# A change to a kernel

A Trainium2 kernel in Tile. Each change is traced through the code before it is run; then its result is given, and at the end why.

## The inputs

From the reference program:

~~~python
D_MODEL = 1024
BATCH = 1
SEQ = 256
DEPTH = 2
CTX_LEN = 256
GRID_W = 64
EPS = 1e-6
NEG = -1e30
LB_FLOOR = 1e-30
ML_HEADS = 4
ML_HD = 96
ML_W = ML_HEADS * ML_HD
ML_CHUNK = 64
M_INIT = -1e30
HG_HEADS = 4
HG_DV = 64
HG_DK = 128
HG_W = HG_HEADS * HG_DV
HG_FW = HG_HEADS * HG_DK
HG_CHUNK = 32
DA_HEADS = 4
DA_HD = 48
DA_VD = 2 * DA_HD
DA_W = DA_HEADS * DA_VD
Q_BLOCK = 128
ROPE_BASE = 10000.0
D_MIX = ML_W + HG_W + DA_W
D_FF = ((8 * D_MODEL + 3 * 256 - 1) // (3 * 256)) * 256
IN_SIZES = (ML_W, ML_W, ML_W, ML_W, 2 * ML_HEADS, 2 * ML_HEADS,
            HG_FW, 2 * HG_FW, HG_W, HG_W,
            2 * DA_HEADS * DA_HD, 2 * DA_HEADS * DA_HD, DA_W)
D_IN = sum(IN_SIZES)
kernel_name = 'hybrid_mlstm_hgrn2_diffattn_dit_block'
_drawn_inputs = setup_inputs
def setup_inputs(seed: int = 0) -> dict:
    key = jax.random.key(seed)
    ks = jax.random.split(key, 24)
    f32 = jnp.float32
    L = DEPTH
    D = D_MODEL
    def nrm(k, shape, s):
        return s * jax.random.normal(k, shape, f32)
    return {
        'x': nrm(ks[0], (BATCH, SEQ, D), 1.0),
        'c': nrm(ks[1], (BATCH, D), 1.0),
        'ctx': nrm(ks[2], (BATCH, CTX_LEN, D), 1.0),
        'c_ctx': nrm(ks[3], (D,), 1.0),
        'w_ada': nrm(ks[4], (L, D, 6 * D), 0.5 * D ** -0.5),
        'b_ada': nrm(ks[5], (L, 6 * D), 0.02),
        'g_pre_mix': 1.0 + nrm(ks[6], (L, D), 0.1),
        'g_post_mix': 1.0 + nrm(ks[7], (L, D), 0.1),
        'g_pre_ffn': 1.0 + nrm(ks[8], (L, D), 0.1),
        'g_post_ffn': 1.0 + nrm(ks[9], (L, D), 0.1),
        'w_in': nrm(ks[10], (L, D, D_IN), D ** -0.5),
        'b_in': nrm(ks[11], (L, D_IN), 0.02),
        'w_out': nrm(ks[12], (L, D_MIX, D), D_MIX ** -0.5),
        'ml_f_bias': jnp.linspace(3.0, 6.0, 2 * ML_HEADS, dtype=f32)[None] + nrm(ks[13], (L, 2 * ML_HEADS), 0.1),
        'ml_norm': 1.0 + nrm(ks[14], (L, ML_W), 0.1),
        'hg_lb': nrm(ks[15], (L, 2 * HG_FW), 1.0),
        'hg_norm': 1.0 + nrm(ks[16], (L, HG_W), 0.1),
        'da_lambda': nrm(ks[17], (L, 4, DA_HD), 0.1),
        'da_norm': 1.0 + nrm(ks[18], (L, DA_VD), 0.1),
        'w_ffn_gate': nrm(ks[19], (L, D, D_FF), D ** -0.5),
        'w_ffn_up': nrm(ks[20], (L, D, D_FF), D ** -0.5),
        'w_ffn_down': nrm(ks[21], (L, D_FF, D), D_FF ** -0.5),
    }
def setup_inputs(seed=0):
    import zlib
    import numpy as np
    out = dict(_drawn_inputs(seed))
    spreads = {}
    factors = {}
    for name, (base, spread) in spreads.items():
        noise = np.random.default_rng([zlib.crc32(name.encode()), seed]).standard_normal(out[name].shape)
        drawn = base * np.exp(spread * noise) if base else spread * noise
        out[name] = jnp.asarray(drawn.astype(out[name].dtype))
    for name, factor in factors.items():
        out[name] = (out[name] * factor).astype(out[name].dtype)
    return out
~~~

## The kernel

This version passes the check below. Parts that the changes do not touch are left out, as marked.

~~~python
import math
from contextlib import ExitStack
import numpy as np
import concourse.bass as bass
import concourse.tile as tile
from concourse import mybir
from concourse.masks import make_identity
from concourse._compat import with_exitstack
F32 = mybir.dt.float32
F32R = mybir.dt.float32r
U8 = mybir.dt.uint8
BF16 = mybir.dt.bfloat16
AF = mybir.ActivationFunctionType
ALU = mybir.AluOpType
AX = mybir.AxisListType
P = 128
D = 1024
KD = D // P
DEPTH = 2
EPS = 1e-6
NEG = -1e30
FLOOR = 1e-30
DFF = 2816
ML_H, ML_D = 4, 96
HG_H, HG_V = 4, 64
DA_H, DA_D, DA_V = 4, 48, 96
GRID_W = 64
O_MLQ, O_MLV, O_MLO, O_MLI = 0, 768, 1152, 1536
O_HGQ, O_HGF, O_HGV = 1552, 2064, 3088
O_DAQ, O_DAV = 3600, 4368
C_U, C_L, C_J, C_COS, C_SIN, C_N = 0, 128, 256, 384, 432, 480
LEVELS = (1, 2, 4, 8, 16, 32, 64)
SMALL = 5
def const_table():
# ... lines 35 to 40 left out
    row = np.repeat(np.arange(n // GRID_W), GRID_W).astype(np.float32)
    col = np.tile(np.arange(GRID_W), n // GRID_W).astype(np.float32)
# ... lines 43 to 49 left out
def mask_table():
    s, t = np.arange(P)[:, None], np.arange(P)[None, :]
    m = [((s % 32) // (2 * lv) == t // (2 * lv)) & ((s % 32) // lv != t // lv) for lv in LEVELS[:SMALL]]
    return np.concatenate([x[:, :32] for x in m], axis=1).astype(np.float32)
def vap(base, off, dims):
    return bass.AP(tensor=base.tensor, offset=base.offset + off,
                   ap=[list(base.ap[0])] + [list(d) for d in dims])
WSP = 2
PK = 7
NPT = 2
NMM = 4
HP1, AHEAD, CHAIN = 20, 2000, 4000
WARM = (7, 0, 10, 0, 2, 4, 6, 3)
NAH = 2
KPOOL = (0, 1, 0, 0, 0, 0, 0)
def lockstep(*gens):
    gens = list(gens)
    while gens:
        for g in list(gens):
            try:
                next(g)
            except StopIteration:
                gens.remove(g)
@with_exitstack
def dit_block(ctx: ExitStack, tc: tile.TileContext, x, c, ctx_in, c_ctx, w_ada, b_ada, g_pre_mix,
# ... lines 75 to 77 left out
    V, S, G, PE, SY = nc.vector, nc.scalar, nc.gpsimd, nc.tensor, nc.sync
    pool = lambda name, bufs=1, **kw: ctx.enter_context(tc.tile_pool(name=name, bufs=bufs, **kw))
# ... lines 80 to 82 left out
    hp = pool("hp")
    yp = pool("yp")
    wp = pool("wp")
    sm = pool("sm", 2)
# ... lines 87 to 93 left out
    def nm(s):
        uid[0] += 1
        return f"{s}_{uid[0]}"
    def pst(shape, mm=False):
        if mm:
            return psm.tile(shape, F32, tag="mm", name=nm("mm"))
        return psx.tile(shape, F32, tag="mx", name=nm("mx"))
    r128 = lambda a: a.rearrange("(k p) -> k p", p=P)
    early = ExitStack()
    ep = early.enter_context(tc.tile_pool(name="early", bufs=1, reuse_waits="tile"))
    rowA = ep.tile([40, P], F32, tag="rows", name="rowA")
    aw0 = ep.tile([P, KD, 2, P], F32, tag="aw", name=nm("aw"), bufs=4)
    def load_aw(aw, k, i):
        SY.dma_start(out=aw[:, :, i, :], in_=w_ada[0, :, i * D + k * P:i * D + (k + 1) * P].rearrange("(k p) n -> p k n", p=P))
# ... lines 108 to 112 left out
    R = [None] * 4
    def load_rows():
        for t in range(4):
            R[t] = res.tile([P, D], F32, tag=f"R{t}", name=nm("R"))
            SY.dma_start(out=R[t], in_=(ctx_in if t < 2 else x)[0, (t % 2) * P:(t % 2 + 1) * P, :])
    load_rows()
    ident = const.tile([P, P], F32, tag="ident", name="ident")
    make_identity(nc, ident)
    acc0 = [pst([P, 512], mm=i < NMM) for i in range(4)]
    def warm(n):
        for _ in range(n):
            PE.matmul(acc0[3][:, :P], lhsT=ident, rhs=ident, start=True, stop=True, skip_group_check=True)
    warm(WARM[0])
    with tc.high_priority(offset=AHEAD):
# ... lines 127 to 129 left out
        cc = const.tile([P, 40], F32, tag="cc", name="cc")
        V.tensor_copy(cc, prow[:, 0:40])
        sig = const.tile([P, 16], F32, tag="sig", name="sig")
        S.activation(sig, cc[:, 0:16], AF.Sigmoid)
        csil = const.tile([P, KD, 32], F32, tag="csil", name="csil")
# ... lines 135 to 137 left out
    esel = const.tile([P, 2, 32], F32, tag="esel", name="esel")
# ... lines 139 to 141 left out
    mhalf = const.tile([P, 16], F32, tag="mhalf", name="mhalf")
    V.memset(mhalf, -0.5)
    adaC, ggd = {}, {}
    ADA_COLS = ((0, D), (2 * D,), (3 * D, 4 * D), (5 * D,))
    def ada_group(l, g, place):
# ... lines 147 to 149 left out
        ba = par.tile([P, 512], F32, tag="ba", name=nm("ba"))
# ... lines 151 to 155 left out
        def load(i, k):
            raw = wp.tile([P, D], F32, tag="araw", name=nm("araw"), bufs=2)
            SY.dma_start(out=raw, in_=w_ada[l, k * P:(k + 1) * P, c01[i]:c01[i] + D])
            return raw
# ... lines 160 to 174 left out
        ps = psa.tile([P, 512], F32, tag="ada", name=nm("ada"))
# ... lines 176 to 180 left out
        if g % 2:
            gp = par.tile([64, 512], F32, tag="gp", name=nm("gp"))
# ... lines 183 to 186 left out
            gd = drp.tile([2, D], F32, tag=f"gd{l}{g}", name=nm("gd"))
# ... lines 188 to 190 left out
        else:
# ... lines 192 to 194 left out
            cm = par.tile([P, 4, 4, 2], F32, tag=f"adaC{g}", name=nm("adaC"))
# ... lines 196 to 200 left out
    def ada_step():
        pace[0] += 1
        if pending and pace[0] % pace[1] == 0:
            try:
                next(pending[0])
            except StopIteration:
                pending.pop(0)
                ada_step_now()
    def ada_step_now():
        if pending:
            try:
                next(pending[0])
            except StopIteration:
                pending.pop(0)
                ada_step_now()
    def ada_flush():
        while pending:
            ada_step_now()
    def wload(srcs, hold=None, eng=None):
        tot = sum(src.shape[1] for src in srcs)
        dims = [P, 4, 256] if tot <= 256 else [P, 2, 512]
        raw = wp.tile(dims, F32, tag="wraw", name=nm("wraw"), bufs=3)
        if hold is not None:
            hi, lo = hold
        else:
            hi = wp.tile(dims, F32R, tag="whi", name=nm("whi"), bufs=2)
            lo = wp.tile(dims, F32R, tag="wlo", name=nm("wlo"), bufs=2)
        n = 0
        for src in srcs:
            nk, w = src.shape[0] // P, src.shape[1]
            SY.dma_start(out=raw[:, :nk, n:n + w], in_=src.rearrange("(k p) n -> p k n", p=P))
            n += w
        with tc.high_priority(offset=AHEAD):
            S.copy(hi[:, :nk, :n], raw[:, :nk, :n])
            (eng or V).tensor_tensor(lo[:, :nk, :n], raw[:, :nk, :n], hi[:, :nk, :n], op=ALU.subtract)
        return hi, lo
    def mm(ps, lhs, rhs, first, last):
        PE.matmul(ps, lhsT=lhs, rhs=rhs, start=first, stop=last, skip_group_check=True)
    def upper(ps, blk, act, t, first):
        hi, _, ks = blk
        for kk, k in enumerate(ks):
            mm(ps, act(0, k, t), hi[:, kk], first and kk == 0, False)
            mm(ps, act(1, k, t), hi[:, kk], False, False)
    def lower(ps, blk, act, t, last):
        _, lo, ks = blk
        for kk, k in enumerate(ks):
            mm(ps, act(0, k, t), lo[:, kk], False, last and k == ks[-1])
    def blocks_of(srcs, holds=None):
        k0 = 0
        for si, pieces in enumerate(srcs):
            nk, n = pieces[0].shape[0] // P, sum(p.shape[-1] for p in pieces)
            hi, lo = wload(pieces, holds and holds[si])
            yield hi[:, :, :n], lo[:, :, :n], range(k0, k0 + nk)
            k0 += nk
    def gemm_tm(srcs, act, tiles, evac, pre=None):
        n = sum(p.shape[-1] for p in srcs[0])
        tiles = list(tiles)
        wide = n > 256
        bank = lambda t: t if wide else t // 2
        banks = {b: pst([P, 512] if wide else [P, 2, 256], mm=True) for b in sorted({bank(t) for t in tiles})}
        dst = lambda t: banks[t][:, :n] if wide else banks[bank(t)][:, t % 2, :n]
        new = lambda t: wide or t - 1 not in tiles or t % 2 == 0
        for si, blk in enumerate(blocks_of(srcs)):
            end = si == len(srcs) - 1
            if pre is not None and end:
                pre()
            if wide and end:
                for t in tiles:
                    upper(dst(t), blk, act, t, si == 0)
                    lower(dst(t), blk, act, t, True)
                    evac([t], dst(t))
            else:
                for t in tiles:
                    upper(dst(t), blk, act, t, si == 0 and new(t))
                for t in tiles:
                    lower(dst(t), blk, act, t, end)
            ada_step()
        if not wide:
            for tb, b in banks.items():
                tt = [t for t in tiles if bank(t) == tb]
                evac(tt, b[:, tt[0] % 2:tt[-1] % 2 + 1, :n])
    def gemm_bt(cols, act, tiles, evac):
        blks = [list(blocks_of(srcs, holds)) for srcs, holds in cols]
        for t in tiles:
            for ci, bl in enumerate(blks):
                ps = pst([P, 512], mm=True)
                for blk in bl:
                    upper(ps, blk, act, t, blk is bl[0])
                for blk in bl:
                    lower(ps, blk, act, t, blk is bl[-1])
                evac(ci, t, ps)
    def gemm_cm(srcs, t0, t1, evac):
        n = srcs[0][0].shape[-1]
        banks = [pst([P, 512], mm=True) for _ in range(n // P)]
        k0 = 0
        for si, pieces in enumerate(srcs):
            nk = pieces[0].shape[0] // P
            hi, lo = wload(pieces)
            end = si == len(srcs) - 1
            for cb, b in enumerate(banks):
                for kk in range(nk):
                    w = hi[:, kk, cb * P:(cb + 1) * P]
                    mm(b[:, :t1 - t0], w, hT[0][:, k0 + kk, t0:t1], si == 0 and kk == 0, False)
                    mm(b[:, :t1 - t0], w, hT[1][:, k0 + kk, t0:t1], False, False)
            for cb, b in enumerate(banks):
                for kk in range(nk):
                    mm(b[:, :t1 - t0], lo[:, kk, cb * P:(cb + 1) * P], hT[0][:, k0 + kk, t0:t1], False, end and kk == nk - 1)
            k0 += nk
            ada_step()
        for cb, b in enumerate(banks):
            evac(cb, b[:, :t1 - t0])
    def w_src(w, c0, n):
        return [[w[kh * 512:(kh + 1) * 512, c0:c0 + n]] for kh in range(2)]
    def mod_cols(l, which):
        cm = adaC[l, 2 * which]
        gk = "gpm" if which == 0 else "gpf"
        gsrc = cols[:, pos[gk, l]:pos[gk, l] + 8]
        u = par.tile([P, 2, KD], F32, tag=f"u{which}", name=nm("u"))
        for r in range(2):
            V.scalar_tensor_tensor(
                out=u[:, r, :].rearrange("p (j c) -> p j c", j=2),
                in0=cm[:, :, 2:4, r].rearrange("p c j -> p j c"), scalar=1.0,
                in1=gsrc.rearrange("p (j c) -> p j c", j=2),
                op0=ALU.add, op1=ALU.mult)
        return (lambda r, k: u[:, r, k:k + 1]), (lambda r, k: cm[:, k % 4, k // 4, r:r + 1])
    def rstd(ss, n, width):
        o = sm.tile([P, 4], F32, tag="rstd", name=nm("rstd"), bufs=8)
        G.tensor_scalar(o[:, :width], ss, 1.0 / n, EPS, ALU.mult, ALU.add)
        G.tensor_tensor(o[:, :width], o[:, :width], mhalf[:, :width], op=ALU.pow)
        return o[:, :width]
    hT = [hp.tile([P, KD, 512], F32R, tag=f"hT{i}", name=f"hT{i}") for i in range(2)]
    hact = lambda i, k, t: hT[i][:, k, t * P:(t + 1) * P]
    def norm_rows(t, xn):
        ss = sm.tile([P, 1], F32, tag="ss", name=nm("ss"), bufs=4)
        S.activation(xn, R[t], AF.Square, accum_out=ss)
        rs = rstd(ss, D, 1)
        V.tensor_scalar_mul(xn, R[t], rs)
        return xn
    def norm_scr(p_, tag, bufs=1):
        a = p_.tile([P, 4, 768], F32, tag=tag, name=nm("nsc"), bufs=bufs)
        return vap(a, 0, [[D, 2], [1, D]]), vap(a, 2 * D, [[512, 2], [256, 2], [1, 256]])
    def norm_T(u, s, hf, scr, xs=None, ahead=True):
        r = 1 if hf == 0 else 0
        xn, hs = scr
# ... lines 345 to 348 left out
        for i in range(2):
            for kp in range(nah):
                for kk in range(2):
                    PE.transpose(pts[kp][:, kk, i, :], xs[i][:, (2 * kp + kk) * P:(2 * kp + kk + 1) * P], ident)
        for kp in range(KD // 2):
            if kp < nah:
                pt = pts[kp]
            else:
                pt = pst([P, 2, 2, P])
                for kk in range(2):
                    for i in range(2):
                        PE.transpose(pt[:, kk, i, :], xs[i][:, (2 * kp + kk) * P:(2 * kp + kk + 1) * P], ident)
            h = hs[:, kp % 2]
            for kk in range(2):
                k = 2 * kp + kk
                src = pt[:, kk].rearrange("p a b -> p (a b)")
                if kk == 0:
                    S.activation(h[:, kk], src, AF.Identity, bias=s(r, k), scale=u(r, k))
                else:
                    V.tensor_scalar(h[:, kk], src, u(r, k), s(r, k), ALU.mult, ALU.add)
            sl = slice(hf * 256, hf * 256 + 256)
            S.copy(hT[0][:, 2 * kp:2 * kp + 2, sl], h)
            V.tensor_sub(hT[1][:, 2 * kp:2 * kp + 2, sl], h, hT[0][:, 2 * kp:2 * kp + 2, sl])
    def post_norm(t, Z, zss, out=None):
        s1 = sm.tile([P, 1], F32, tag="ss", name=nm("ss"), bufs=4)
        V.tensor_scalar(zss, zss, 1.0 / D, EPS, ALU.mult, ALU.add, accum_out=s1)
        rs = sm.tile([P, 1], F32, tag="rstd", name=nm("rstd"), bufs=8)
        G.tensor_tensor(rs, s1, mhalf[:, :1], op=ALU.pow)
        for c_ in (slice(0, D),) if out is None else (slice(0, D // 2), slice(D // 2, D)):
            V.scalar_tensor_tensor(out=R[t][:, c_], in0=Z[:, c_], scalar=rs, in1=R[t][:, c_], op0=ALU.mult, op1=ALU.add)
            if out is not None:
                SY.dma_start(out=out[0, (t - 2) * P:(t - 1) * P, c_], in_=R[t][:, c_])
    def gate_rows(l, which, r, p_):
        t = p_.tile([P, D], F32, tag=f"gg{r}", name=nm("gg"))
        G.dma_start(out=t, in_=ggd[l, which][r].partition_broadcast(P))
        return t
# ... lines 385 to 387 left out
    b1 = const.tile([P, KD], F32, tag="b1", name="b1")
    V.tensor_scalar_add(b1, cc[:, 32:40], 1.0)
    ars, w0s = {}, {}
    def first_mod(k):
        aw = aw0
        if k > 0:
            aw = ep.tile([P, KD, 2, P], F32, tag="aw", name=nm("aw"), bufs=4)
# ... lines 395 to 398 left out
        ps = psa.tile([P, 256], F32, tag="ada", name=nm("ada"))
        for i in range(2):
            for j in range(4):
                PE.matmul(ps[32 * j:32 * j + 32, :], lhsT=csil[:, 2 * j + i, :],
                          rhs=aw[:, 2 * j + i].rearrange("p a b -> p (a b)"), start=i == 0, stop=i == 1, skip_group_check=True)
        ars[k] = ep.tile([P, 2, P], F32, tag="ar", name=nm("ar"), bufs=2)
        with tc.high_priority(offset=AHEAD):
            V.tensor_copy(ars[k], ps.rearrange("p (a b) -> p a b", a=2))
    def first_norm(k):
# ... lines 408 to 412 left out
        us = ep.tile([P, 3, 2], F32, tag="us", name=nm("us"), bufs=4)
        V.reduce_sum(us[:, 0:2], vap(pt, 0, [[P, 2], [1, 2], [32, 4]]), axis=AX.X)
        V.tensor_scalar(us[:, 2], us[:, 1], b1[:, k:k + 1], cc[:, 16 + k:17 + k], ALU.add, ALU.mult)
        V.tensor_scalar_add(us[:, 0], us[:, 0], cc[:, 24 + k:25 + k])
# ... lines 417 to 421 left out
        h = ep.tile([P, 4, P], F32, tag="h0", name=nm("h0"), bufs=2)
# ... lines 423 to 428 left out
    def first_product(k):
        hi, lo = (w[:, k % 2, :N0] for w in w0s[k // 2])
        if k == 0:
            warm(WARM[7])
        for t in range(4):
            mm(acc0[t][:, :N0], hact(0, k, t), hi, k == 0, False)
            mm(acc0[t][:, :N0], hact(0, k, t), lo, False, False)
        for t in range(4):
            mm(acc0[t][:, :N0], hact(1, k, t), hi, False, k == KD - 1)
    for k in range(KD + 2):
        if k < KD:
            first_mod(k)
        if k == PK:
            b0_first = vap(stg.tile([P, 4, 768], F32, tag="qk", name=nm("b0")), 0, [[1, 512]])
# ... lines 443 to 446 left out
            rows = ep.tile([P, P], F32, tag="prow", name="rows")
# ... lines 448 to 455 left out
            ct = const.tile([P, C_N], F32, tag="ct", name="ct")
            SY.dma_start(out=ct, in_=ctab)
            lmask = const.tile([P, 32 * SMALL], U8, tag="lmask", name="lmask")
            lmf = ep.tile([P, 32 * SMALL], F32, tag="lmf", name="lmf")
            SY.dma_start(out=lmf, in_=mtab)
        if k == 0:
            xn = ep.tile([P, 4, D], F32, tag="xn", name="xn")
# ... lines 463 to 472 left out
    cols = const.tile([P, P], F32, tag="cols", name="cols")
    V.tensor_copy(cols, prow)
    col = lambda key, i=0: cols[:, pos[key] + i:pos[key] + i + 1]
    ones = const.tile([P, P], F32, tag="ones", name="ones")
    G.memset(ones, 1.0)
    ident2 = const.tile([P, 64], F32R, tag="ident2", name="ident2")
    V.tensor_tensor(ident2, ident[:, 0:64], ident[:, 64:128], op=ALU.add)
    Um, Lm, Jm = (ct[:, o:o + P] for o in (C_U, C_L, C_J))
    lbt = const.tile([P, 8, 8], F32, tag="lbt", name="lbt")
# ... lines 482 to 494 left out
    for l in range(DEPTH):
        full = l == 0
# ... lines 497 to 500 left out
        if full:
            turn = [0]
            def place0(kinds):
                turn[0] ^= 2
                return {r: res.tile([P, D], F32, tag=f"R{turn[0] + r}", name=nm("acc")) for r in kinds}
            pending += [ada_group(0, g, place0) for g in (1, 2)]
        mst = ExitStack()
        Y = {t: yp.tile([P, D], F32, tag=f"Y{t}", name=nm("Y")) for t in qt}
        mix = mst.enter_context(tc.tile_pool(name=f"mix{l}", bufs=1, reuse_waits="tile"))
        class Bias:
            def __init__(self, parts, p_=None):
                self.parts, self.row, self.pool = parts, None, p_
            def load(self):
                if self.row is None:
                    if self.pool is None:
                        self.row = mix.tile([P, 256], F32, tag="brow", name=nm("brow"), bufs=2)
                    else:
                        self.row = self.pool.tile([P, 512], F32, tag="brow", name=nm("brow"))
                    o = 0
                    for p in self.parts:
                        SY.dma_start(out=self.row[:, o:o + p.shape[-1]], in_=p.partition_broadcast(P))
                        o += p.shape[-1]
            def __getitem__(self, sl):
                return self.row[sl]
            def over(self, a, b, n):
                return self.row[:, a:b].unsqueeze(1).to_broadcast([P, n, b - a])
        def head_norm(src, tiles, d, y0, gain, act):
            n = len(tiles)
            sq = mix.tile([P, 4, ML_D], F32, tag="hsq", name=nm("hsq"), bufs=1)[:, :n, :d]
            ss = sm.tile([P, 4], F32, tag="hss", name=nm("hss"), bufs=4)
            if act:
                for i in range(n):
                    S.activation(sq[:, i], src[:, i], AF.Square, accum_out=ss[:, i:i + 1])
            else:
                V.tensor_mul(sq, src, src)
                V.reduce_sum(ss[:, :n], sq, axis=AX.X)
            rs = rstd(ss[:, :n], d, n)
            for i, t in enumerate(tiles):
                yv = Y[t][:, y0:y0 + d]
                V.scalar_tensor_tensor(out=yv, in0=src[:, i], scalar=rs[:, i:i + 1], in1=yv if gain is None else gain,
                                       op0=ALU.mult, op1=ALU.mult)
        Vda = mix.tile([P, 4, 384], F32, tag="Vda", name=nm("Vda"))
        Vml = mix.tile([P, 4, ML_H, ML_D + 1], F32, tag="Vml", name=nm("Vml"))
        G.memset(Vml[:, :, :, ML_D:ML_D + 1], 1.0)
        gt = mix.tile([P, 4, 16], F32, tag="gt", name=nm("gt"))
        Fs = mix.tile([P, 4, 2, 4], F32, tag="Fs", name=nm("Fs"))
        gpd = mix.tile([P, 4, 2, 32], F32, tag="gpd", name=nm("gpd"))
        Mr = mix.tile([64, 512], F32, tag="Mr", name=nm("Mr"))
        Mp = mix.tile([P, 512], F32R, tag="Mp", name=nm("Mp"))
        en = mix.tile([P, 4, 2, 4], F32, tag="en", name=nm("en"))
        hst = ExitStack()
        hg = hst.enter_context(tc.tile_pool(name=f"hg{l}", bufs=1, reuse_waits="tile"))
        Vhg = hg.tile([P, 4, 256], F32, tag="Vhg", name=nm("Vhg"))
# ... lines 554 to 556 left out
        def b0_load():
            if l > 0:
                b0.load()
            G.tensor_tensor(b0[:, 136:144], b0[:, 136:144], b0[:, 400:408], op=ALU.add)
        def ev_first(tt, ps):
            for dst, c0, n in ((Vda[:, tt[0], 256:384], 0, 128), (gt[:, tt[0], :], 128, 16), (Vhg[:, tt[0], :], 144, 256)):
                V.tensor_tensor(dst, ps[:, c0:c0 + n], b0[:, c0:c0 + n], op=ALU.add)
# ... lines 564 to 572 left out
        def ml_gates():
            lf = hg.tile([P, 4, 8], F32, tag="lf", name=nm("lf"))
            tmp = hg.tile([P, 4, 8], F32, tag="lft", name=nm("lft"))
# ... lines 576 to 580 left out
            ls = hg.tile([P, 4, 8], F32, tag="ls", name=nm("ls"))
# ... lines 582 to 600 left out
            cma = hg.tile([64, 512], F32, tag="cma", name=nm("cma"))
            cmb = hg.tile([64, 512], F32, tag="cmb", name=nm("cmb"))
# ... lines 603 to 614 left out
        Ohg = hg.tile([P, 4, 256], F32, tag="Ohg", name=nm("Ohg"))
        Fh, Kh, Qh = {}, {}, {}
        nbf = const.tile([P, 8], F32, tag=f"nbf{l}", name=f"nbf{l}")
        G.tensor_scalar(nbf, cols[:, pos["bqf", l] + 4:pos["bqf", l] + 12], -1.0, 0.0, ALU.mult, ALU.add)
        def hg_proj(hpair):
            for dd in range(2):
                def ev_f(cb, ps, dd=dd):
                    h = 2 * hpair + cb
                    if dd == 0:
                        Fh[h] = hg.tile([P, 2, 512], F32, tag="Fh", name=nm("Fh"), bufs=2)
                        Kh[h] = hg.tile([P, 2, 512], F32, tag="Kh", name=nm("Kh"), bufs=2)
# ... lines 626 to 635 left out
            def ev_q(cb, ps):
                h = 2 * hpair + cb
                Qh[h] = hg.tile([P, 512], F32, tag="Qraw", name=nm("Qraw"), bufs=2)
                S.activation(Qh[h][:, q0:], ps, AF.Sigmoid, bias=col(("bqf", l), h))
                V.scalar_tensor_tensor(out=Qh[h][:, q0:], in0=ps, scalar=col(("bqf", l), h), in1=Qh[h][:, q0:],
                                       op0=ALU.add, op1=ALU.mult)
            gemm_cm(w_src(w_in[l], O_HGQ + hpair * 256, 256), q0, 512, ev_q)
        nt = len(qt)
        def hg_mix(h):
            F_, K_, q_ = Fh[h], Kh[h], Qh[h]
            Q = hg.tile([P, 2, 512], F32, tag="Qd", name=nm("Qd"), bufs=2)
            ks = hg.tile([P, 512], F32, tag="Ck", name=nm("ksum"), bufs=2)
            att = hg.tile([P, 4, P], F32, tag="att", name=nm("att"), bufs=2)
            V.tensor_tensor(ks[:, q0:], K_[:, 0, q0:], K_[:, 1, q0:], op=ALU.add)
            atd = hg.tile([P, 4, 32], F32, tag="atd", name=nm("atd"), bufs=2)
# ... lines 651 to 659 left out
            T = F_
            for li, m in enumerate(LEVELS):
                n = 512 // m
                C = hg.tile([P, 512], F32, tag="Ck", name=nm("Ck"), bufs=2)
# ... lines 664 to 696 left out
                T2 = hg.tile([P, 2, n // 2], F32, tag=f"T{li % 2}{h % 2}", name=nm("T"))
                V.tensor_tensor(T2, vap(T, 0, [[n, 2], [2, n // 2]]), vap(T, 1, [[n, 2], [2, n // 2]]), op=ALU.mult)
                T = T2
                yield
            odd = h % 2
            att2 = hg.tile([P, 512], F32, tag="Ck" if odd else "att2", name=nm("att2"), bufs=1 + odd).rearrange("p (a b) -> p a b", a=4)
# ... lines 703 to 715 left out
            att3 = hg.tile([P, 512], F32, tag="Ck" if odd else "att3", name=nm("att3"), bufs=1 + odd).rearrange("p (a b) -> p a b", a=2)
# ... lines 717 to 723 left out
        def hg_out(h0):
# ... lines 725 to 731 left out
            oT = hg.tile([P, 2, 512], F32, tag="Qd", name=nm("oT"), bufs=2)[:, 0, :]
            S.copy(oT[:, q0:], po[:, q0:])
            pt = pst([P, 4, P])
            for t in qt:
                PE.transpose(pt[:, t, :], oT[:, t * P:(t + 1) * P], ident)
            S.copy(Ohg[:, qt[0]:, h0 * HG_V:(h0 + 2) * HG_V], pt[:, qt[0]:])
        hg_proj(0)
        ml_gates()
# ... lines 740 to 742 left out
        def ev_g(tt, ps):
            for i, t in enumerate(tt):
                g_ = Y[t][:, 384:640]
                V.tensor_add(g_, ps[:, i], bg[:, :])
                sg = hg.tile([P, 256], F32, tag="sgt", name=nm("sgt"), bufs=1)
                S.activation(sg, g_, AF.Sigmoid)
                V.tensor_mul(g_, g_, sg)
        hg_proj(1)
        gemm_tm(w_src(w_in[l], O_HGV + 256, 256), hact, qt, ev_g, pre=bg.load)
        lockstep(hg_mix(2), hg_mix(3))
        hg_out(2)
        for h in range(HG_H):
            head_norm(Ohg[:, qt[0]:, h * HG_V:(h + 1) * HG_V], qt, HG_V, 384 + h * HG_V, None, False)
        hst.close()
        def add_bias(dst, w, nb, bb):
            return lambda tt, ps: V.tensor_tensor(dst[:, tt[0]:tt[-1] + 1, w:w + nb], ps[:, :, :nb],
                                                  bb.over(0, nb, len(tt)), op=ALU.add)
        qk = stg.tile([P, 4, 768], F32, tag="qk", name=nm("qk"))
        for i in range(3):
            bb = Bias([b_in[l, O_DAQ + i * 256:O_DAQ + (i + 1) * 256]])
            gemm_tm(w_src(w_in[l], O_DAQ + i * 256, 256), hact, qt if i == 0 else range(4), add_bias(qk, i * 256, 256, bb), pre=bb.load)
        bb = Bias([b_in[l, O_DAV:O_DAV + 256]])
        gemm_tm(w_src(w_in[l], O_DAV, 256), hact, range(4), add_bias(Vda, 0, 256, bb), pre=bb.load)
        wst = ExitStack()
        mlw = wst.enter_context(tc.tile_pool(name=f"mlw{l}", bufs=1, reuse_waits="tile"))
        dst_ = ExitStack()
        da = dst_.enter_context(tc.tile_pool(name=f"da{l}", bufs=1, reuse_waits="tile"))
        lv = da.tile([P, 4, DA_D], F32, tag="lv", name=nm("lv"))
        G.dma_start(out=lv, in_=da_lambda[l].rearrange("a d -> (a d)").partition_broadcast(P))
        dgain = da.tile([P, DA_V], F32, tag="dgain", name=nm("dgain"))
        G.dma_start(out=dgain, in_=da_norm[l].partition_broadcast(P))
        G.tensor_scalar(dgain, dgain, 1.0 - lam_init, 0.0, ALU.mult, ALU.add)
        lp = da.tile([P, 2, DA_D], F32, tag="lp", name=nm("lp"))
        V.tensor_mul(lp, lv[:, 0::2, :], lv[:, 1::2, :])
        lm = da.tile([P, 4], F32, tag="lm", name=nm("lm"))
        V.reduce_sum(lm[:, 0:2], lp, axis=AX.X)
        S.activation(lm[:, 0:2], lm[:, 0:2], AF.Exp)
        V.tensor_sub(lm[:, 2:3], lm[:, 1:2], lm[:, 0:1])
        V.tensor_scalar_add(lm[:, 3:4], lm[:, 2:3], -lam_init)
        qkT = [da.tile([P, 4, 512], F32, tag=f"qkT{i}", name=nm("qkT")) for i in range(2)]
        for t in range(4):
            pad = da.tile([P, 16, 64], F32, tag="e", name=nm("pad"), bufs=2)
            G.memset(pad[:, :, DA_D:64], 0.0)
            u0_ = 0 if t in qt else 8
            if t < 2:
                G.tensor_scalar(pad[:, u0_:, 0:DA_D], qk[:, t, u0_ * DA_D:768].rearrange("p (u d) -> p u d", d=DA_D),
                                1.0, 0.0, ALU.mult, ALU.add)
            else:
                src = qk[:, t, :].rearrange("p (u a b e) -> p u a b e", u=16, a=2, b=2)
                dv = pad[:, :, 0:DA_D].rearrange("p u (a b e) -> p u a b e", a=2, b=2)
                tab = lambda o: ct[:, o + 24 * (t - 2):o + 24 * (t - 2) + 24].rearrange(
                    "p (a e) -> p a e", a=2).unsqueeze(1).to_broadcast([P, 16, 2, 12])
                cs, sn = tab(C_COS), tab(C_SIN)
                ra = da.tile([P, 16, 2, 12], F32, tag="ra", name=nm("ra"), bufs=1)
# ... lines 797 to 800 left out
                ra = da.tile([P, 16, 2, 12], F32, tag="ra", name=nm("ra"), bufs=1)
                V.tensor_tensor(dv[:, :, :, 1, :], x1, sn, op=ALU.mult)
                V.tensor_tensor(ra, x2, cs, op=ALU.mult)
                V.tensor_tensor(dv[:, :, :, 1, :], dv[:, :, :, 1, :], ra, op=ALU.add)
            for i in range(2):
                if i == 0 and t not in qt:
                    continue
                pt = pst([P, 4, P])
                for pr_ in range(4):
                    PE.transpose(pt[:, pr_, :], pad[:, i * 8 + 2 * pr_:i * 8 + 2 * pr_ + 2, :].rearrange("p u d -> p (u d)"), ident)
                S.copy(qkT[i][:, :, t * P:(t + 1) * P], pt)
        sc = DA_D ** -0.5
        def da_tile(t):
            nk = 512 if t >= 2 else 256
            n_ = nk // P
            for h in range(DA_H):
                mx = sm.tile([P, 8], F32, tag="damx", name=nm("damx"), bufs=4)
                pp = []
                for j in range(2):
                    ps = pst([P, 512])
                    PE.matmul(ps[:, :nk], lhsT=qkT[0][64 * j:64 * j + DA_D, h, t * P:(t + 1) * P],
                              rhs=qkT[1][64 * j:64 * j + DA_D, h, :nk], start=True, stop=True)
                    V.reduce_max(mx[:, j:j + 1], ps[:, :nk], axis=AX.X)
                    pp.append(ps)
                V.tensor_scalar_mul(mx[:, 2:4], mx[:, 0:2], -sc)
                e = da.tile([P, 2, 512], F32, tag="e", name=nm("e"), bufs=2)
                for j in range(2):
                    S.activation(e[:, j, :nk], pp[j][:, :nk], AF.Exp, bias=mx[:, 2 + j:3 + j], scale=sc, accum_out=mx[:, 4 + j:5 + j])
                yield
                V.reciprocal(mx[:, 6:8], mx[:, 4:6])
                V.tensor_mul(mx[:, 7:8], mx[:, 7:8], lm[:, 3:4])
                a = e[:, 0]
                V.tensor_scalar_mul(a[:, :nk], a[:, :nk], mx[:, 6:7])
                V.scalar_tensor_tensor(out=a[:, :nk], in0=e[:, 1, :nk], scalar=mx[:, 7:8], in1=a[:, :nk], op0=ALU.mult, op1=ALU.add)
                pt = pst([P, 4, P])
                for kt in range(n_):
                    PE.transpose(pt[:, kt, :], a[:, kt * P:(kt + 1) * P], ident)
                aT = da.tile([P, 4, P], F32, tag="aT", name=nm("aT"), bufs=2)
                S.copy(aT[:, :n_], pt[:, :n_])
                yield
                po = pst([P, DA_V])
                for kt in range(n_):
                    PE.matmul(po, lhsT=aT[:, kt, :], rhs=Vda[:, kt, h * DA_V:(h + 1) * DA_V],
                              start=kt == 0, stop=kt == n_ - 1)
                Oda = da.tile([P, 1, DA_V], F32, tag="Oda", name=nm("Oda"), bufs=2)
                S.copy(Oda[:, 0], po)
                head_norm(Oda, (t,), DA_V, 640 + h * DA_V, dgain, True)
                yield
        fwd = lambda s_, lo, hi: [(max(s_ * P, lo), hi)]
        rev = lambda s_, lo, hi: [(max(a, lo), min(b, hi)) for a, b in
                                  {0: [(0, 128), (256, 512)], 1: [(0, 512)], 2: [(256, 384)], 3: [(256, 512)]}[s_]]
        Ws = {}
        def ml_W(h, hf):
            lo, hi = hf * 256, hf * 256 + 256
            W = Ws[h, hf] = {}
            for d_ in range(2):
                c_ = 32 * d_ + h
                pm = pst([P, 256])
                PE.matmul(pm, lhsT=ident2[:, c_:c_ + 1].to_broadcast([P, P]), rhs=Mp[:, lo:hi], start=True, stop=True)
                for s_ in range(2 * hf + 2):
                    rng = [(a, b) for a, b in (rev if d_ else fwd)(s_, lo, hi) if b > a]
                    if not rng:
                        continue
                    a0 = min(a for a, _ in rng)
                    Dt = mlw.tile([P, max(b for _, b in rng) - a0], F32, tag=f"W{d_}{s_ if hf else ((0, 3), (2, 0))[d_][s_]}",
                                  name=nm("Dt"), bufs=ML_H)
                    W[d_, s_] = Dt, rng, a0
                    for a, b in rng:
                        S.activation(Dt[:, a - a0:b - a0], pm[:, a - lo:b - lo], AF.Exp, bias=gpd[:, s_, d_, h:h + 1], scale=-1.0)
                    a = s_ * P - a0
                    if s_ >= 2 * hf:
# ... lines 872 to 875 left out
        def chain(*gens):
            for g in gens:
                yield from g
        def spaced(gen, n):
            for _ in gen:
                for _ in range(n):
                    yield
        w_all = spaced(chain(*[ml_W(h, 1) for h in range(ML_H)]), WSP)
        if full:
            lockstep(chain(da_tile(2), da_tile(0)), chain(da_tile(3), da_tile(1)), w_all)
        else:
            lockstep(da_tile(2), da_tile(3), w_all)
        for i in range(3):
            bb = Bias([b_in[l, O_MLV + i * 256:O_MLV + (i + 1) * 256]])
            def ev_vo(tt, ps, i=i, bb=bb):
                c_ = 0
                while c_ < 256:
                    a = i * 256 + c_
                    if a < 384:
                        h, o = divmod(a, ML_D)
                        w = min(ML_D - o, 256 - c_, 384 - a)
                        V.tensor_tensor(Vml[:, tt[0]:tt[-1] + 1, h, o:o + w], ps[:, :, c_:c_ + w],
                                        bb.over(c_, c_ + w, len(tt)), op=ALU.add)
                    else:
                        w = 256 - c_
# ... lines 901 to 905 left out
                    c_ += w
            gemm_tm(w_src(w_in[l], O_MLV + i * 256, 256), hact, range(4) if i < 2 else qt, ev_vo, pre=bb.load)
        mqk = stg.tile([P, 4, 768], F32, tag="qk", name=nm("mqk"))
        for i in range(3):
            bb = Bias([b_in[l, O_MLQ + i * 256:O_MLQ + (i + 1) * 256]])
            gemm_tm(w_src(w_in[l], O_MLQ + i * 256, 256), hact, qt if i == 0 else range(4), add_bias(mqk, i * 256, 256, bb), pre=bb.load)
        dst_.close()
        gst = ExitStack()
        ggp = gst.enter_context(tc.tile_pool(name=f"gg{l}", bufs=1, side="right", reuse_waits="tile"))
        dst_ = ExitStack()
        ml = dst_.enter_context(tc.tile_pool(name=f"ml{l}", bufs=1, reuse_waits="tile"))
        mTs = {}
        def ml_T(h):
            mT = ml.tile([ML_D, 2, 512], F32, tag="mT", name=nm("mT"), bufs=4)
            mTs[h] = mT
            for i in range(2):
                tt = qt if i == 0 else range(4)
                pt = pst([P, 4, P])
                for t in tt:
                    PE.transpose(pt[:ML_D, t, :], mqk[:, t, i * 384 + h * ML_D:i * 384 + (h + 1) * ML_D], ident)
                t0 = tt[0]
                src = pt[:ML_D, t0:, :].rearrange("p a b -> p (a b)")
                if i == 0:
                    S.copy(mT[:, 0, t0 * P:], src)
                else:
                    S.mul(mT[:, 1, :], src, ML_D ** -0.5)
        def ml_half(h, hf):
            mT = mTs[h]
            lo, hi = hf * 256, hf * 256 + 256
            W = Ws.pop((h, hf))
# ... lines 936 to 951 left out
            rd = sm.tile([P, 2, 2], F32, tag="rd", name=nm("rd"), bufs=4)
# ... lines 953 to 956 left out
            Oml = ml.tile([P, 2, ML_D], F32, tag="Oml", name=nm("Oml"), bufs=4)
# ... lines 958 to 963 left out
        gcol = par.tile([P, KD], F32, tag="gcol", name=nm("gcol"))
# ... lines 965 to 981 left out
        zbank = {}
        def out_mm(t, cb, w, k0, upper, first, last):
            ps = zbank[t, cb // 2][:, cb % 2]
            for kk in range(4):
                mm(ps, hact(0, k0 + kk, t), w[:, kk], first and cb % 2 == kk == 0, last and kk == 3)
                if upper:
                    mm(ps, hact(1, k0 + kk, t), w[:, kk], False, False)
        def ev_z(t, j):
            ps = zbank[t, j].rearrange("p a b -> p (a b)")
            cs_ = slice(j * 512, (j + 1) * 512)
            V.tensor_mul(Z[t][:, cs_], ps, gg1[0 if t >= 2 else 1][:, cs_])
            sq = sm.tile([P, 512], BF16, tag="sqz", name=nm("sqz"), bufs=1)
            S.activation(sq, ps, AF.Square, accum_out=zss[t][:, j:j + 1])
        def out_first(hf):
            tt_ = (2 * hf, 2 * hf + 1)
            for t in tt_:
                for j in range(2):
                    zbank[t, j] = pst([P, 2, 256], mm=True)
            for cb in range(4):
                hi, lo = wload([w_out[l, 512:1024, cb * 256:(cb + 1) * 256]])
                for t in tt_:
                    out_mm(t, cb, hi, 4, True, True, False)
                for t in tt_:
                    out_mm(t, cb, lo, 4, False, False, False)
        def out_rest(hf):
            tt_ = (2 * hf, 2 * hf + 1)
            for t in tt_:
                Z[t] = yp.tile([P, D], F32, tag=f"Y{t}", name=nm("Z"))
                zss[t] = sm.tile([P, 2], F32, tag=f"zss{t}", name=nm("zss"))
            ws = {}
            for cb in range(4):
                hi, lo = ws[cb] = wload([w_out[l, 0:512, cb * 256:(cb + 1) * 256]])
                if full or cb < 2:
                    for t in tt_:
                        out_mm(t, cb, hi, 0, True, False, False)
                    for t in tt_:
                        out_mm(t, cb, lo, 0, False, False, True)
                        if cb % 2:
                            ev_z(t, cb // 2)
            if not full:
                for t in tt_:
                    for i in range(2):
                        for cb in (2, 3):
                            out_mm(t, cb, ws[cb][i], 0, i == 0, False, i == 1)
                    with tc.high_priority(offset=CHAIN):
                        ev_z(t, 1)
                        post_norm(t, Z[t], zss[t])
        ada_flush()
        if full:
            load_rows()
        for h in range(ML_H):
            ml_T(h)
        if full:
            gg1 = {r: gate_rows(l, 0, r, ggp) for r in (0, 1)}
            y_T(1, (2, 3))
# ... lines 1037 to 1052 left out
        if l + 1 < DEPTH:
            accq = stg.tile([P, 4, 768], F32, tag="qk", name=nm("accq"))
            turn1 = [0]
            def place1(kinds):
                turn1[0] ^= 1
                if turn1[0]:
                    return {r: vap(accq, D * r, [[1, D]]) for r in kinds}
                return {r: ff.tile([P, D], F32, tag="acc", name=nm("acc")) if r else vap(accq, 2 * D, [[1, D]]) for r in kinds}
            pending += [ada_group(l, 3, place1)] + [ada_group(l + 1, g, place1) for g in range(4)]
        with tc.tile_pool(name=f"ff{l}", bufs=1, reuse_waits="tile") as ff:
# ... lines 1063 to 1065 left out
            for hf in halves:
                scr = norm_scr(ff, "nsc")
                if full:
                    for t in (2 * hf, 2 * hf + 1):
                        post_norm(t, Z[t], zss[t])
                    norm_T(u1, s1_, hf, scr, ahead=False)
                else:
                    with tc.high_priority(offset=CHAIN):
                        norm_T(u1, s1_, hf, scr)
            Z = {t: yp.tile([P, D], F32, tag=f"Y{t}", name=nm("Z")) for t in qt}
            zss = {t: sm.tile([P, 2], F32, tag=f"zss{t}", name=nm("zss")) for t in qt}
            groups = [(0, 8), (8, 8), (16, 6)]
            for gi, (c0, ncb) in enumerate(groups):
                GT = {}
                if gi == len(groups) - 1:
                    gg = {r: gate_rows(l, 1, r, ggp) for r in ((0, 1) if full else (0,))}
                alloc = lambda: [ff.tile([P, 2, 512], F32R, tag=f"GT{i}", name=nm("GT"), bufs=4) for i in range(2)]
                blocks = [(cp, q0, 512) for cp in range(ncb // 2)]
                if full and gi == 0:
                    blocks = [(cp, a, a + 256) for a in (256, 0) for cp in range(NPT)] + blocks[NPT:]
                for cp, a, b in blocks:
                    cc_ = (c0 + 2 * cp) * P
                    if cp not in GT:
                        GT[cp] = alloc()
                    n = b - a
                    sgs = {}
                    def ev_gate(cb, ps):
                        sg = ff.tile([P, 512], F32, tag="sg", name=nm("sg"), bufs=3)
                        S.activation(sg[:, :n], ps, AF.Silu)
                        sgs[cb] = sg
                    def ev_up(cb, ps, cp=cp):
                        sg = sgs[cb]
                        V.tensor_mul(sg[:, :n], sg[:, :n], ps)
                        S.copy(GT[cp][0][:, cb, a:b], sg[:, :n])
                        V.tensor_sub(GT[cp][1][:, cb, a:b], sg[:, :n], GT[cp][0][:, cb, a:b])
                    gemm_cm(w_src(w_gate[l], cc_, 256), a, b, ev_gate)
                    gemm_cm(w_src(w_up[l], cc_, 256), a, b, ev_up)
                last = gi == len(groups) - 1
                if last and l + 1 < DEPTH:
                    ada_flush()
                    u0, s0 = mod_cols(l + 1, 0)
                gact = lambda i, k, t: GT[k // 2][i][:, k % 2, t * P:(t + 1) * P]
                def d_src(cb):
                    return [[w_down[l, (c0 + k) * P:(c0 + k + 2) * P, cb * 512:(cb + 1) * 512]] for k in range(0, ncb, 2)]
                def ev_d(t, ps, cb):
                    cs_ = slice(cb * 512, (cb + 1) * 512)
                    zs = Z[t][:, cs_]
                    if gi == 0:
                        V.tensor_copy(zs, ps)
                    else:
                        V.tensor_add(zs, zs, ps)
                    if last:
                        sq = sm.tile([P, 512], BF16, tag="sqz", name=nm("sqz"), bufs=1)
                        S.activation(sq, zs, AF.Square, accum_out=zss[t][:, cb:cb + 1])
                        (V if cb else G).tensor_tensor(zs, zs, gg[1 if t < 2 else 0][:, cs_], op=ALU.mult)
                for tt_ in ([(0, 1), (2, 3)] if last and full else [qt]):
                    for cb in range(2):
                        if last and cb:
                            hold = [ff.tile([P, 2, 512], F32R, tag=f"GT{i}", name=nm("wh"), bufs=4) for i in range(2)]
# ... lines 1125 to 1127 left out
                    if last:
                        with tc.high_priority(offset=CHAIN):
                            for t in tt_:
                                post_norm(t, Z[t], zss[t], out if l == DEPTH - 1 else None)
                            if l + 1 < DEPTH and tt_[0] == 0:
                                norm_T(u0, s0, 0, norm_scr(ff, "nsc"))
                            elif l + 1 < DEPTH:
                                scr = norm_scr(stg, "qk")
                                xs = [norm_rows(t, scr[0][:, t - 2]) for t in tt_]
                                def late_norm(u=u0, s=s0, scr=scr, xs=xs):
                                    with tc.high_priority(offset=CHAIN):
                                        norm_T(u, s, 1, scr, xs)
        gst.close()
_INS = ['x', 'c', 'ctx', 'c_ctx', 'w_ada', 'b_ada', 'g_pre_mix', 'g_post_mix', 'g_pre_ffn', 'g_post_ffn',
        'w_in', 'b_in', 'w_out', 'ml_f_bias', 'ml_norm', 'hg_lb', 'hg_norm', 'da_lambda', 'da_norm',
        'w_ffn_gate', 'w_ffn_up', 'w_ffn_down']
def kernel(**inputs):
    import concourse.bacc as _bacc
    from concourse.bass_utils import run_bass_kernel_spmd as _run
    nc = _bacc.Bacc("TRN2", target_bir_lowering=False, num_devices=1)
    arrays, args = {}, []
    named = [(n, np.ascontiguousarray(np.asarray(inputs[n]))) for n in _INS]
    named += [("ctab", const_table()), ("mtab", mask_table())]
    for name, a in named:
        arrays[f"in_{name}_dram"] = a
        args.append(nc.dram_tensor(f"in_{name}_dram", a.shape, mybir.dt.from_np(a.dtype), kind="ExternalInput").ap())
    args.append(nc.dram_tensor("out_0_dram", (1, 256, D), F32, kind="ExternalOutput").ap())
# ... lines 1155 to 1159 left out
~~~

## The check

Each version is built for the chip and then run in the instruction-level simulator with its race detector on. The run must end, and the outputs must be finite and agree with the reference within bounds. A version can fail by a data race, a semaphore race, a deadlock, NaN or inf, wrong values, a read of memory that it has not written, or a refusal by the build. The simulator fills memory that was never written with NaN and refuses most reads of bytes that still belong to an earlier tile. Tile gives a tile its slot at its first write; tiles of one tag take their slots in the order in which the code first writes them, while other ready work may be reordered; a deadlock over slots is found when the kernel is built.

## Change 1, to the kernel above

~~~diff
--- before.py
+++ after.py
@@ -289,7 +289,7 @@
                 for blk in bl:
                     lower(ps, blk, act, t, blk is bl[-1])
                 evac(ci, t, ps)
-    def gemm_cm(srcs, t0, t1, evac):
+    def gemm_cm(srcs, t0, t1, evac, pair=False):
         n = srcs[0][0].shape[-1]
         banks = [pst([P, 512], mm=True) for _ in range(n // P)]
         k0 = 0
@@ -300,6 +300,9 @@
             for cb, b in enumerate(banks):
                 for kk in range(nk):
                     w = hi[:, kk, cb * P:(cb + 1) * P]
+                    if pair:
+                        mm(b.rearrange("p (a b) -> p a b", a=2), w, hTa[:, :, k0 + kk, t0:t1], si == 0 and kk == 0, False)
+                        continue
                     mm(b[:, :t1 - t0], w, hT[0][:, k0 + kk, t0:t1], si == 0 and kk == 0, False)
                     mm(b[:, :t1 - t0], w, hT[1][:, k0 + kk, t0:t1], False, False)
             for cb, b in enumerate(banks):
@@ -308,7 +311,7 @@
             k0 += nk
             ada_step()
         for cb, b in enumerate(banks):
-            evac(cb, b[:, :t1 - t0])
+            evac(cb, b if pair else b[:, :t1 - t0])
     def w_src(w, c0, n):
         return [[w[kh * 512:(kh + 1) * 512, c0:c0 + n]] for kh in range(2)]
     def mod_cols(l, which):
@@ -328,7 +331,8 @@
         G.tensor_scalar(o[:, :width], ss, 1.0 / n, EPS, ALU.mult, ALU.add)
         G.tensor_tensor(o[:, :width], o[:, :width], mhalf[:, :width], op=ALU.pow)
         return o[:, :width]
-    hT = [hp.tile([P, KD, 512], F32R, tag=f"hT{i}", name=f"hT{i}") for i in range(2)]
+    hTa = hp.tile([P, 2, KD, 512], F32R, tag="hT", name="hT")
+    hT = [hTa[:, i] for i in range(2)]
     hact = lambda i, k, t: hT[i][:, k, t * P:(t + 1) * P]
     def norm_rows(t, xn):
         ss = sm.tile([P, 1], F32, tag="ss", name=nm("ss"), bufs=4)
@@ -814,23 +818,24 @@
             nk = 512 if t >= 2 else 256
             n_ = nk // P
             for h in range(DA_H):
-                mx = sm.tile([P, 8], F32, tag="damx", name=nm("damx"), bufs=4)
-                pp = []
+                mx = sm.tile([P, 8], F32, tag="damx", name=nm("damx"), bufs=6)
+                pp = [pst([P, 512]) for _ in range(2)] if nk > 256 else [pst([P, 2, 256])]
+                pv = [pp[j][:, :] if nk > 256 else pp[0][:, j] for j in range(2)]
                 for j in range(2):
-                    ps = pst([P, 512])
-                    PE.matmul(ps[:, :nk], lhsT=qkT[0][64 * j:64 * j + DA_D, h, t * P:(t + 1) * P],
-                              rhs=qkT[1][64 * j:64 * j + DA_D, h, :nk], start=True, stop=True)
-                    V.reduce_max(mx[:, j:j + 1], ps[:, :nk], axis=AX.X)
-                    pp.append(ps)
+                    PE.matmul(pv[j], lhsT=qkT[0][64 * j:64 * j + DA_D, h, t * P:(t + 1) * P],
+                              rhs=qkT[1][64 * j:64 * j + DA_D, h, :nk], start=True, stop=True, skip_group_check=True)
+                    if nk > 256:
+                        V.reduce_max(mx[:, j:j + 1], pv[j], axis=AX.X)
+                if nk <= 256:
+                    V.reduce_max(mx[:, 0:2], pp[0], axis=AX.X)
                 V.tensor_scalar_mul(mx[:, 2:4], mx[:, 0:2], -sc)
                 e = da.tile([P, 2, 512], F32, tag="e", name=nm("e"), bufs=2)
                 for j in range(2):
-                    S.activation(e[:, j, :nk], pp[j][:, :nk], AF.Exp, bias=mx[:, 2 + j:3 + j], scale=sc, accum_out=mx[:, 4 + j:5 + j])
+                    S.activation(e[:, j, :nk], pv[j], AF.Exp, bias=mx[:, 2 + j:3 + j], scale=sc, accum_out=mx[:, 4 + j:5 + j])
                 yield
                 V.reciprocal(mx[:, 6:8], mx[:, 4:6])
-                V.tensor_mul(mx[:, 7:8], mx[:, 7:8], lm[:, 3:4])
+                V.scalar_tensor_tensor(out=mx[:, 7:8], in0=mx[:, 7:8], scalar=mx[:, 4:5], in1=lm[:, 3:4], op0=ALU.mult, op1=ALU.mult)
                 a = e[:, 0]
-                V.tensor_scalar_mul(a[:, :nk], a[:, :nk], mx[:, 6:7])
                 V.scalar_tensor_tensor(out=a[:, :nk], in0=e[:, 1, :nk], scalar=mx[:, 7:8], in1=a[:, :nk], op0=ALU.mult, op1=ALU.add)
                 pt = pst([P, 4, P])
                 for kt in range(n_):
@@ -843,7 +848,7 @@
                     PE.matmul(po, lhsT=aT[:, kt, :], rhs=Vda[:, kt, h * DA_V:(h + 1) * DA_V],
                               start=kt == 0, stop=kt == n_ - 1)
                 Oda = da.tile([P, 1, DA_V], F32, tag="Oda", name=nm("Oda"), bufs=2)
-                S.copy(Oda[:, 0], po)
+                S.activation(Oda[:, 0], po, AF.Copy, scale=mx[:, 6:7])
                 head_norm(Oda, (t,), DA_V, 640 + h * DA_V, dgain, True)
                 yield
         fwd = lambda s_, lo, hi: [(max(s_ * P, lo), hi)]
@@ -1091,15 +1096,25 @@
                     sgs = {}
                     def ev_gate(cb, ps):
                         sg = ff.tile([P, 512], F32, tag="sg", name=nm("sg"), bufs=3)
-                        S.activation(sg[:, :n], ps, AF.Silu)
+                        if full:
+                            S.activation(sg[:, :n], ps, AF.Silu)
+                        else:
+                            S.copy(sg[:, n:], ps[:, n:])
+                            V.tensor_tensor(sg[:, :n], ps[:, :n], sg[:, n:], op=ALU.add)
+                            S.activation(sg[:, :n], sg[:, :n], AF.Silu)
                         sgs[cb] = sg
                     def ev_up(cb, ps, cp=cp):
                         sg = sgs[cb]
-                        V.tensor_mul(sg[:, :n], sg[:, :n], ps)
+                        if full:
+                            V.tensor_mul(sg[:, :n], sg[:, :n], ps)
+                        else:
+                            S.copy(sg[:, n:], ps[:, n:])
+                            V.tensor_tensor(sg[:, n:], ps[:, :n], sg[:, n:], op=ALU.add)
+                            V.tensor_mul(sg[:, :n], sg[:, :n], sg[:, n:])
                         S.copy(GT[cp][0][:, cb, a:b], sg[:, :n])
                         V.tensor_sub(GT[cp][1][:, cb, a:b], sg[:, :n], GT[cp][0][:, cb, a:b])
-                    gemm_cm(w_src(w_gate[l], cc_, 256), a, b, ev_gate)
-                    gemm_cm(w_src(w_up[l], cc_, 256), a, b, ev_up)
+                    gemm_cm(w_src(w_gate[l], cc_, 256), a, b, ev_gate, pair=not full)
+                    gemm_cm(w_src(w_up[l], cc_, 256), a, b, ev_up, pair=not full)
                 last = gi == len(groups) - 1
                 if last and l + 1 < DEPTH:
                     ada_flush()
~~~

### Trace

1. The hunks, in order.
- `gemm_cm` gains `pair`: one matmul writes `b` viewed as [P, 2, 256] with rhs `hTa[:, :, k0 + kk, t0:t1]`; the whole bank goes to `evac`. PSUM tag "mm".
- `hT`: two tiles of pool `hp` become one tile `hTa` [P, 2, KD, 512], tag "hT", with two views.
- `da_tile`: "damx" bufs 4 to 6; for `nk` = 256 both score matmuls write one "mx" tile [P, 2, 256]; one `reduce_max`; `skip_group_check=True`.
- `da_tile`: the softmax scaling moves into `mx[:, 7:8]` and into the copy to `Oda`.
- FFN: `ev_gate` and `ev_up` add the two bank halves when not `full`; `pair=not full`.

2. `hTa`. The size is 2 × 8 × 512 × 4 = 32768 bytes per partition, equal to the two 16384-byte tiles it replaces. `norm_T` writes `hT[0][:, 2 * kp:2 * kp + 2, sl]` and `hT[1][...]` through the views, so both halves are written under the new name. In the paired rhs the later dims are [4096, 2] and [1, 256]. Does the step of 4096 leave the partition row? The row holds 8192 elements and the largest offset is 4096 + 7 × 512 + 511 = 8191, which lies inside it. The step fits 16 bits. The writes in `first_norm` and `y_T` are left out.

3. Paired `gemm_cm`, layer 1. The definition of `q0` is left out; the pair form fits only `t1 - t0` = 256, which `blocks = [(cp, q0, 512)]` gives for `q0` = 256. With two banks, `si` in 0..1 and `nk` = 4:
- `si` = 0, `kk` = 0: `start` is true, all 512 columns are written: columns 0:256 = hi·hT[0], columns 256:512 = hi·hT[1].
- `kk` = 1..3 accumulate on both halves; the `lo` loop adds lo·hT[0] on `b[:, :256]`.
- `si` = 1: `k0` = 4, the same with `start` false; `stop` falls on the last `lo` matmul.

Does one output exceed a bank? 512 fp32 values are 2048 bytes, exactly one bank. The sum of the halves holds the same three terms as before.

4. The evacuations, `n` = 256. `S.copy(sg[:, n:], ps[:, n:])` writes the upper half of `sg` before `V.tensor_tensor(sg[:, :n], ps[:, :n], sg[:, n:], op=ALU.add)` reads it. That instruction has one PSUM input and one SBUF input, which is legal. Can ScalarE and VectorE read the bank together? The add depends on the copy through `sg[:, n:]`, so it starts after it. In `ev_up` the copy overwrites `sg[:, n:]` after the gate's add has read it, a dependency Tile tracks on the tile; then `sg[:, n:]` becomes the full up product and `sg[:, :n]` becomes silu(gate) × up. No new "sg" tile is taken, so two of three slots stay live per block.

5. The scaling algebra. Let s0 = `mx[:, 4]`, s1 = `mx[:, 5]`, and `lm[:, 3]` = −λ. Before: a = e0/s0 − λ·e1/s1. After: `mx[:, 7]` = (1/s1) × s0 × (−λ), so a = e0 − λ·s0·e1/s1, and `scale=mx[:, 6:7]` divides the product with `Vda` by s0. Is the partition of `po` the query that `mx` is indexed by? `lhsT=aT[:, kt, :]` has keys on partitions and queries as columns, so `po` has queries on partitions, matching `mx`. The results agree. The `scalar_tensor_tensor` operands are fp32 SBUF slices starting at partition 0. Whether the builder accepts a pointer scale on `AF.Copy` without a bias the Trainium skill does not say; it stays open as a small build risk.

6. "damx" lifetime. `mx` is now read after the second `yield`. Two `da_tile` chains run in `lockstep`, so two tiles are live in trace order against six slots. Growth is 2 × 32 bytes per partition. No slot cycle arises from this tag.

7. Scores for `t` = 2, 3 (`nk` = 512). `pp = [pst([P, 512]) for _ in range(2)]` gives two live tiles, each a bank of its own. The `j` = 0 tile is first written before the `j` = 1 tile, as in the original order. The two matmuls target different banks, which closes the concern for these tiles and for all of layer 1, where only `da_tile(2)` and `da_tile(3)` run.

8. Scores for `t` = 0, 1 (`nk` = 256), reached in layer 0 by `chain(da_tile(2), da_tile(0))` after four heads of tile 2. `pp = [pst([P, 2, 256])]` is 2048 bytes, one bank. For `h` = 0:
- `j` = 0: lhsT and rhs on partitions 0:48, output `pp[0][:, 0]`, bytes 0..1023, partitions 0..127.
- `j` = 1: lhsT and rhs on partitions 64:112, output `pp[0][:, 1]`, bytes 1024..2047, partitions 0..127.

First question: does the second `start=True` spoil the first result? It clears the written-bits of the bank and not the data, and nothing accumulates on bytes 0..1023 afterwards, so the values survive for `reduce_max` and the `Exp`.

9. Second question: may the two matmuls be in flight together? The Trainium skill, "TensorE: Matmul & The Clock Gate", states that the row position of a matmul follows the start partition of its operands and that matmuls in distinct row groups run concurrently, starting a few nanoseconds apart. Start partitions 0 and 64 are different row tiles: 48 rows cover row groups 0–1 and 2–3. The Trainium skill, "PSUM — Partial Sum Buffer", states that different row tiles must not access one bank at the same time, that software must synchronise them, and that such writes into one bank and quadrant raise the collision error. Both outputs cover all four quadrants of the same bank.

10. What lies between them? In the old code each `j` had its own `ps = pst([P, 512])`. In the new code `V.reduce_max` inside the loop is guarded by `if nk > 256`, so for `nk` = 256 the two `PE.matmul` calls are traced back to back. They write disjoint bytes and neither reads the other's output, so no data dependency joins them. Tile gives two TensorE instructions on one bank queue order only, and in-order start and end do not exclude overlap. Any wait on the second matmul is for `qkT`, written long before. `skip_group_check=True` adds no wait. The pair recurs for four heads in each of tiles 0 and 1, eight times in layer 0.

11. Weighing. Steps 2 to 7 close on printed lines, with a small open risk of a build refusal at the strided float32r rhs or the `AF.Copy` scale, which would come first if it existed but has no support in the code. Step 10 leaves two writes from different row tiles into one PSUM bank with no semaphore between them, and this holds on every schedule. The forecast is a PSUM bank conflict reported at the second score matmul of `da_tile(0)` or `da_tile(1)` in layer 0.

Verdict before the run: it fails with a data race (chance of passing: 14 in 100).

### Result

The version failed with a data race.

~~~text
PsumBankConflict: PSUM bank conflict (core 0): PE WRITE(mx_540_3218) and the earlier PE WRITE(mx_540_3218) both use PSUM bank 5, partitions 0-31, and nothing orders them: the earlier instruction is PE instruction #1941 and engine PE is only synchronized with PE instructions through #1912. PSUM collision: two Tensor Engine matmuls from different row tiles (stationary operands at SBUF partitions 0 and 64, tiling mode 64x128) write the same PSUM bank quadrant (partitions 0-127 and 0-127) without ordering. The PE array runs different row tiles of one tiling mode concurrently; on trn2 this is NRT error 1004 (PSUM_COLLISION) at 4 or more fp32 columns per matmul and silently wrong sums at 1-2 columns.
Prior Instruction I-3219 :  PE Matmult wait:S[Activation_49]>=236 out=[dt.float32@mx_540_3218_set:[[512, 128], [1, 256]]] in=[dt.float32@qkT_404_2790_set:[[2048, 48], [1, 256]], dt.float32@qkT_403_2789_set:[[2048, 48], [1, 128]]] start_tensor_calc=True stop_tensor_calc=True tile_size=(64, 128) tile_position=(0, 0) 
Current Instruction I-3220 :  PE Matmult out=[dt.float32@mx_540_3218_set+256:[[512, 128], [1, 256]]] in=[dt.float32@qkT_404_2790_set+131072:[[2048, 48], [1, 256]], dt.float32@qkT_403_2789_set+131072:[[2048, 48], [1, 128]]] start_tensor_calc=True stop_tensor_calc=True tile_size=(64, 128) tile_position=(64, 0)  update:S[PE_49]+=3
~~~

## Trying a fix

Step 10 found it: I-3219 and I-3220 are the `j` = 0 and `j` = 1 writes of mx_540_3218 in bank 5, from row tiles (0, 0) and (64, 0). The repair puts a wait between them; an unguarded `reduce_max` keeps the shared bank.

~~~diff
--- before.py
+++ after.py
@@ -825,8 +825,5 @@
                     PE.matmul(pv[j], lhsT=qkT[0][64 * j:64 * j + DA_D, h, t * P:(t + 1) * P],
                               rhs=qkT[1][64 * j:64 * j + DA_D, h, :nk], start=True, stop=True, skip_group_check=True)
-                    if nk > 256:
-                        V.reduce_max(mx[:, j:j + 1], pv[j], axis=AX.X)
-                if nk <= 256:
-                    V.reduce_max(mx[:, 0:2], pp[0], axis=AX.X)
+                    V.reduce_max(mx[:, j:j + 1], pv[j], axis=AX.X)
                 V.tensor_scalar_mul(mx[:, 2:4], mx[:, 0:2], -sc)
                 e = da.tile([P, 2, 512], F32, tag="e", name=nm("e"), bufs=2)
~~~

The `j` = 0 `reduce_max` waits for the first matmul, and the second matmul, writing the bank that VectorE reads, waits for that reduction, so the two row tiles are ordered. This rests on Tile serializing two engines on one bank even for disjoint bytes. Tile counts and PSUM space stay unchanged. The layer 1 paired products lie after the failure and could hide a second fault, though their arithmetic closes. Chance of passing: 86 in 100.

The patched version passed the check.

The pass confirms that the `j` = 0 `reduce_max` between the two score matmuls orders them, and that the layer 1 paired products hide no second fault from the check; the patched version was not run on a chip. The patch cures the fault and keeps the shared bank. It gives up the single `reduce_max` over both halves and the overlap of the two matmuls for `nk` = 256. Other hunks were not tested alone.

## Why change 1 failed

The rule comes from the Trainium skill, "PSUM — Partial Sum Buffer": different row tiles must not write one bank and quadrant at once, and software must order them. Queue order is not enough, since row tiles overlap.

Before the change, `ps = pst([P, 512])` per `j` protected the same matmuls, because two live PSUM tiles never share a bank.

The fault is real on a chip: that page reports error 1004 at 4 or more fp32 columns per matmul, and these have 256.

The trace in hindsight. The forecast of the trace was right, and steps 8 to 10 decided it. Step 2 left the `hT` writes in `first_norm` and `y_T` open, and step 3 took `q0` = 256 although its definition is left out. On the doubt of step 5, the page on ScalarE lists a `[128,1]` pointer among the forms that an activation's scale may take. Step 11 says that the lack of a semaphore holds on every schedule; the run shows it for one. The patched version keeps `hTa`, the paired rhs and the pointer scale on `AF.Copy`, so the build doubts of steps 5 and 11 are settled, and its outputs agree with the reference in the simulator; on a chip those hunks are not run. The offsets in the message place the pair in `da_tile(0)` at `h` = 0: the 128-column operand has no offset in I-3219 and 131072 = 64 × 2048 in I-3220, which leaves nothing for `h` × 512 or `t * P`.

To carry over. When a change packs two matmul outputs into one PSUM tile to save a bank, compare the start partitions of their operands. If they fall in different row tiles of one tiling mode and write the same quadrants, disjoint columns do not make the writes safe; each needs its own bank, or a wait or an explicit drain between them.
